# A change to a kernel

A Trainium2 kernel in raw Bass. Each change is traced through the code before it is run; then its result is given, and at the end why.

## The inputs

From the reference program:

~~~python
D_MODEL = 1024
BATCH = 1
SEQ = 256
DEPTH = 1
DEC_BATCH = 1
DEC_SEQ = 1024
PAST_LEN = 128
HEAD_DIM = 64
MIX_WIDTH = D_MODEL
ATTN_WIDTH = MIX_WIDTH // 2
GMLP_WIDTH = MIX_WIDTH - ATTN_WIDTH
N_ATTN_HEADS = ATTN_WIDTH // HEAD_DIM
N_GMLP_GROUPS = GMLP_WIDTH // HEAD_DIM
IN_PROJ_WIDTH = 3 * ATTN_WIDTH + 2 * GMLP_WIDTH
GMLP_CHUNK = 128
DILATED_BRANCHES = ((128, 1), (512, 4), (2048, 16))
ATTN_BLOCK = 64
N_REL_BUCKETS = 32
REL_MAX_DISTANCE = 1024
N_EXPERTS = 16
EC_CAPACITY_FACTOR = 2
D_FF_EXPERT = 2816
DEEPNORM_ALPHA = (2 * DEPTH) ** 0.25
DEEPNORM_BETA = (8 * DEPTH) ** -0.25
LN_EPS = 1e-5
kernel_name = 'hybrid_dilated_attn_gmlp_ec_moe_encoder'
_drawn_inputs = setup_inputs
def setup_inputs(seed: int = 0) -> dict:
    key = jax.random.key(seed)
    ks = jax.random.split(key, 20)
    f32 = jnp.float32
    nrm = lambda k, shape, s: jax.random.normal(k, shape, f32) * s
    return {
        'x_prompt': nrm(ks[0], (BATCH, SEQ, D_MODEL), 1.0),
        'x_sample': nrm(ks[1], (DEC_BATCH, DEC_SEQ, D_MODEL), 1.0),
        'rel_bias_table': nrm(ks[2], (N_REL_BUCKETS, N_ATTN_HEADS), 0.5),
        'w_in': nrm(ks[3], (DEPTH, D_MODEL, IN_PROJ_WIDTH), D_MODEL ** -0.5),
        'b_in': nrm(ks[4], (DEPTH, IN_PROJ_WIDTH), 0.02),
        'gmlp_ln_g': 1.0 + nrm(ks[5], (DEPTH, GMLP_WIDTH), 0.02),
        'gmlp_ln_b': nrm(ks[6], (DEPTH, GMLP_WIDTH), 0.02),
        'gmlp_w_s': nrm(ks[7], (DEPTH, N_GMLP_GROUPS, GMLP_CHUNK, GMLP_CHUNK), GMLP_CHUNK ** -0.5),
        'gmlp_b_s': 1.0 + nrm(ks[8], (DEPTH, N_GMLP_GROUPS, GMLP_CHUNK), 0.02),
        'w_out': nrm(ks[9], (DEPTH, MIX_WIDTH, D_MODEL), MIX_WIDTH ** -0.5 * DEEPNORM_BETA),
        'ln1_g': 1.0 + nrm(ks[10], (DEPTH, D_MODEL), 0.02),
        'ln1_b': nrm(ks[11], (DEPTH, D_MODEL), 0.02),
        'w_router': nrm(ks[12], (DEPTH, D_MODEL, N_EXPERTS), D_MODEL ** -0.5),
        'w_gate': nrm(ks[13], (DEPTH, N_EXPERTS, D_MODEL, D_FF_EXPERT), D_MODEL ** -0.5),
        'w_up': nrm(ks[14], (DEPTH, N_EXPERTS, D_MODEL, D_FF_EXPERT), D_MODEL ** -0.5),
        'w_down': nrm(ks[15], (DEPTH, N_EXPERTS, D_FF_EXPERT, D_MODEL), D_FF_EXPERT ** -0.5 * DEEPNORM_BETA),
        'ln2_g': 1.0 + nrm(ks[16], (DEPTH, D_MODEL), 0.02),
        'ln2_b': nrm(ks[17], (DEPTH, D_MODEL), 0.02),
    }
def setup_inputs(seed=0):
    import zlib
    import numpy as np
    out = dict(_drawn_inputs(seed))
    spreads = {}
    factors = {'b_in': 4.726,
     'gmlp_ln_g': 28.297,
     'gmlp_ln_b': 29.089,
     'gmlp_b_s': 32.613,
     'ln1_b': 2.676,
     'ln2_g': 8.137,
     'ln2_b': 8.21,
     'rel_bias_table': 5.874,
     'ln1_g': 2.688}
    for name, (base, spread) in spreads.items():
        noise = np.random.default_rng([zlib.crc32(name.encode()), seed]).standard_normal(out[name].shape)
        drawn = base * np.exp(spread * noise) if base else spread * noise
        out[name] = __import__('jax').numpy.asarray(drawn.astype(out[name].dtype))
    for name, factor in factors.items():
        out[name] = (out[name] * factor).astype(out[name].dtype)
    return out
~~~

## The kernel

This version passes the check below. Parts that the changes do not touch are left out, as marked.

~~~python
import math
from contextlib import ExitStack
import numpy as np
import concourse.bass as bass
from concourse import mybir
F32 = mybir.dt.float32
F32R = mybir.dt.float32r
U32 = mybir.dt.uint32
ALU = mybir.AluOpType
ACT = mybir.ActivationFunctionType
AX_X = mybir.AxisListType.X
P = 128
D = 1024
KT = D // P
L_PROMPT, L_SAMPLE = 256, 1024
TOKENS = L_PROMPT + L_SAMPLE
TILES = TOKENS // P
PT = L_PROMPT // P
HEADS, HD = 8, 64
AW = HEADS * HD
E_IN = 5 * AW
EXPERTS, FF = 16, 2816
FT = FF // P
CAP_P, CAP_S = 2 * L_PROMPT // EXPERTS, 2 * L_SAMPLE // EXPERTS
SLOTS = CAP_S + CAP_P
ALPHA = 2.0 ** 0.25
EPS = 1e-5
N_BUCKETS, MAX_DIST = 32, 1024
REL = 2 * L_SAMPLE
BIAS_W = L_SAMPLE - P + L_SAMPLE
MASKED = -1e30
CHUNK = 512
CHUNKS = [(c, min(CHUNK, FF - c)) for c in range(0, FF, CHUNK)]
NC = len(CHUNKS)
GU_UNITS = 44
UNITS = GU_UNITS + FT
RING = 16
SPLIT = 6
W_COLS = 256
UW = 1024
QUARTER = 256
FIN_RING = 4
def chunk_of(u):
    c = min(u // 8, NC - 1)
    nk = UW // CHUNKS[c][1]
    pair = (u - 8 * c) // 2
    return c, range(nk * pair, nk * pair + nk), u % 2
BATCH_ENDS = [7, 15, 23, 31, 39, 43, 51, 59, 65]
NB = len(BATCH_ENDS)
FIRST_OF_BATCH = {end - (end - ([-1] + BATCH_ENDS)[i]) + 1: i for i, end in enumerate(BATCH_ENDS)}
CHUNK_END = [8 * c + 7 for c in range(NC - 1)] + [GU_UNITS - 1]
TURN_AT = [8 * c + 15 for c in range(NC - 2)] + [47, 51]
XS_TURN_AT = 55
FIN_AT = range(20, 60, 4)
def relative_rows():
    rel = (L_SAMPLE - 1) - np.arange(REL)
    half = N_BUCKETS // 2
# ... lines 58 to 63 left out
    rows = np.zeros((N_BUCKETS + 1, REL), np.float32)
    rows[bucket, np.arange(REL)] = 1.0
    rows[N_BUCKETS] = np.where(count > 0, np.log(np.maximum(count, 1)), MASKED)
    return rows
def build(nc, a, outs):
# ... lines 69 to 71 left out
    x1_d = nc.dram_tensor("x1_rows", (TOKENS, D), F32, kind="Internal").ap()
    acc_d = nc.dram_tensor("acc_rows", (TOKENS, D), F32, kind="Internal").ap()
    rel_d = nc.dram_tensor("rel_bias", (HEADS, REL), F32, kind="Internal").ap()
    def token_rows(prompt, sample, t):
        return prompt[0, t * P:(t + 1) * P, :] if t < PT else sample[0, (t - PT) * P:(t - PT + 1) * P, :]
    with ExitStack() as ctx:
        def sem(name):
            return ctx.enter_context(nc.semaphore(name))
        psum = ctx.enter_context(nc.psum_tensor("banks", [P, 8, 512], F32))
        HI, LO = 0, 1
        def place(name, start, *shape, dt=F32):
            with ExitStack() as alone:
                if start:
                    alone.enter_context(nc.sbuf_tensor(name + "_below", [P, start], F32))
                return alone.enter_context(nc.sbuf_tensor(name, [P, *shape], dt))[(slice(None),) * (1 + len(shape))]
# ... lines 87 to 91 left out
        gm = place("gm", 32768, TILES, AW)
# ... lines 93 to 105 left out
        def q_tile(et):
            return qT_first[:, et, :] if et < 3 else qT_last[:, 0, :]
# ... lines 108 to 115 left out
        att = place("att", 20480, TILES, AW)
# ... lines 117 to 119 left out
        x_again = place("x_again", 16384, 2, D)
# ... lines 121 to 123 left out
        ax1 = place("ax1", 8192, 2, D)
        resid = place("resid", 10240, 2, D)
        x1 = place("x1", 12288, 2, D)
        x1T = place("x1T", 14336, 2, KT, P)
        aff_a = place("aff_rows", 18432, L_SAMPLE // 2)
        aff_b = place("aff_rows_next", 16384, L_SAMPLE // 2)
        top = place("top", 19456, 3, CAP_S)
        top_val, top_idx, top_idf = top[:, 0, :], top[:, 1, :].bitcast(U32), top[:, 2, :]
        aff = place("aff", 18944, 2, P)
# ... lines 133 to 159 left out
        id4 = place("quarter_rows", 17408, P)
# ... lines 161 to 163 left out
        ident = place("ident", 52480, P)
# ... lines 165 to 189 left out
        s_dch = sem("dve_chain")
# ... lines 191 to 193 left out
        s_wout, s_ln1, s_xa = sem("wout_in"), sem("ln1_in"), [sem(f"x_again{i}") for i in range(2)]
# ... lines 195 to 197 left out
        s_x1, s_ax1, s_x1st = sem("x1_ready"), sem("ax1_ready"), [sem(f"x1_stored{i}") for i in range(2)]
        s_x1T, s_x1Tc, s_log = sem("x1T_done"), sem("x1T_copied"), sem("logits_done")
        s_smx, s_sexp, s_aff, s_affT, s_affTc = (sem("logit_max"), sem("logit_exp"), sem("aff_ready"),
                                                 sem("affT_done"), sem("affT_copied"))
# ... lines 202 to 215 left out
        AHEAD = 2
# ... lines 217 to 224 left out
        CH = [(0, 512), (512, 512), (1024, 256)]
        BLOCKS = [("gv", 4 * AW), ("gu", 3 * AW), ("v", 2 * AW), ("k", AW), ("q", 0)]
        WUNITS = [(name, half, c + half * W_COLS) for name, c in BLOCKS for half in range(AW // W_COLS)]
        for name, half, _ in WUNITS:
# ... lines 229 to 241 left out
        unit_jobs = [1 + max(n for n, j in enumerate(jobs) if j[0] == name and
                             (j[1][0] // 2 == half if name in ("q", "k") else j[1][0] == half))
                     for name, half, _ in WUNITS]
        units = [(h, g, qt) for h in range(HEADS) for g in range(2)
                 for qt in range(PT if g == 0 else TILES - PT)]
        NU = len(units)
        glen = (L_PROMPT, L_SAMPLE)
        HU = NU // HEADS
        PIECES = [(0, L_PROMPT), (L_PROMPT, L_SAMPLE)]
        HIGH_STEPS = [(what, piece) for piece in range(2) for what in ("k again", "q", "k")]
        LOW_STEPS = [(what, piece) for piece in range(2) for what in ("q", "k")]
        gtile = (0, PT)
        def pair(e, c):
            first = (7 * e + c) % 3 * 2
            return first, first + 1
        def short_bank(e, c):
            return 6 + (7 * e + c) % 2
        def xs_banks(e):
            return *pair(e - 1, NC - 2), pair(e - 1, NC - 1)[1], short_bank(e - 1, NC - 1)
        block = ctx.enter_context(nc.Block())
        def unit_src(e, u):
            if u < GU_UNITS:
                c, ks, kind = chunk_of(u)
                c0, n = CHUNKS[c]
                return (w_gate, w_up)[kind][e, ks[0] * P:(ks[-1] + 1) * P, c0:c0 + n].rearrange("(k p) f -> p k f", p=P)
            return w_down[e, (u - GU_UNITS) * P:(u - GU_UNITS + 1) * P, :]
        def unit_dst(n):
            if n % UNITS < GU_UNITS:
                return raw[:, n % RING, :].rearrange("p (k f) -> p k f", k=len(chunk_of(n % UNITS)[1]))
            return raw[:, n % RING, :]
        @block.sync
        def _(sp):
            def load_win(n):
                if n >= 2:
                    sp.wait_ge(s_wl, n - 1)
                c = WUNITS[n][2]
                sp.dma_start(win_raw[:, n % 2], w_in[:, c:c + W_COLS].rearrange("(k p) f -> p k f", p=P)).then_inc(s_win[n % 2], 16)
            load_win(0)
            for t in range(TILES):
                sp.dma_start(x_rows[:, t], token_rows(a["x_prompt"], a["x_sample"], t)).then_inc(s_x[t], 16)
                if t == 5:
                    load_win(1)
# ... lines 284 to 300 left out
            def load_relT(h):
                if h >= 2:
                    sp.wait_ge(s_scored, 10 * (h - 1))
                src = bass.AP(tensor=rel_d.tensor, offset=h * REL, ap=[[1, P], [1, BIAS_W]])
                sp.dma_start(relT[:, h % 2, :], src).then_inc(s_relT[h % 2], 16)
            load_relT(0)
            load_relT(1)
            for i, name in enumerate(("ln1_g", "ln1_b")):
                sp.dma_start(ln1[:, i, :], a[name][0:1, :].to_broadcast([P, D])).then_inc(s_ln1, 16)
            sp.dma_start(wr, a["w_router"][0].rearrange("(k p) e -> p k e", p=P)).then_inc(s_ln1, 16)
            def load_x(t):
                if t >= 2:
                    sp.wait_ge(s_res, t - 1)
                sp.dma_start(x_again[:, t % 2], token_rows(a["x_prompt"], a["x_sample"], t)).then_inc(s_xa[t % 2], 16)
            for h in range(2, HEADS):
                load_relT(h)
            sp.wait_ge(s_sl, len(LOW_STEPS) * HEADS)
            sp.dma_start(wout[:, :, :], w_out.rearrange("(k p) f -> p k f", p=P)).then_inc(s_wout, 16)
            sp.wait_ge(s_qk, NU)
            load_x(0)
            load_x(1)
            for t in range(TILES):
                if t + 2 < TILES:
                    load_x(t + 2)
                sp.wait_ge(s_x1, t + 1)
                sp.dma_start(x1_d[t * P:(t + 1) * P, :], x1[:, t % 2]).then_inc(s_x1st[t % 2], 16)
                sp.wait_ge(s_ax1, t + 1)
                sp.dma_start(acc_d[t * P:(t + 1) * P, :], ax1[:, t % 2]).then_inc(s_x1st[t % 2], 16)
            for i in range(2):
                sp.wait_ge(s_x1st[i], 32 * (TILES // 2))
            for u in range(RING):
                if u == 12:
                    sp.wait_ge(s_x1T, TILES)
                if u == 14:
                    sp.wait_ge(s_log, TILES)
                sp.dma_start(unit_dst(u), unit_src(0, u)).then_inc(s_unit_in[u], 16)
            for i, name in enumerate(("ln2_g", "ln2_b")):
                sp.dma_start(ln2[:, i, :], a[name][0:1, :].to_broadcast([P, D])).then_inc(s_ln2, 16)
            for n in range(RING, EXPERTS * UNITS):
                e, u = divmod(n - RING, UNITS)
# ... lines 341 to 344 left out
        def _(pe):
# ... lines 346 to 348 left out
            def job(name):
                n = jn[0]
                assert jobs[n][0] == name
                if n >= 8:
                    eng, c = jobs[n - 8][2], freed[n - 8]
                    if c > waited[eng]:
                        pe.wait_ge(s_free[eng], c)
                        waited[eng] = c
                jn[0] += 1
                return psum[:, n % 8, :], jobs[n][1]
            def three_parts(out, w_of, x_of, first, last_one):
                for n, (wp, xp) in enumerate(((HI, HI), (HI, LO), (LO, HI))):
                    last = nc.tensor.matmul(out, w_of(wp), x_of(xp), start=first and n == 0, stop=last_one and n == 2)
                return last
            def turn_x(t):
                pe.wait_ge(s_x[t], 16)
                for i in range(2):
                    bank, _ = job("xT")
                    for k in range(4):
                        last = nc.tensor.transpose(bank[:, k * P:(k + 1) * P], x_rows[:, t, (4 * i + k) * P:(4 * i + k + 1) * P], ident)
                    last.then_inc(s_job, 1)
            def rows_unit(name, w, t):
                bank, _ = job(name)
                for k in range(KT):
                    last = three_parts(bank[:, 0:W_COLS], lambda p: x_parts[:, p, k, t * P:(t + 1) * P],
                                       lambda p: w[:, p, k, :], k == 0, k == KT - 1)
                last.then_inc(s_job, 1)
# ... lines 376 to 452 left out
                    nk = glen[g] // P
                    for kt in range(nk):
                        last = nc.tensor.matmul(psum[:, 6 + m % 2, 0:HD], probsT[:, m % 2, kt, :],
                                                v_rows[:, gtile[g] + kt, h * HD:(h + 1) * HD],
                                                start=kt == 0, stop=kt == nk - 1)
                    last.then_inc(s_pv, 1)
            pe.wait_ge(s_att, NU)
            pe.wait_ge(s_ln1, 48)
            def cat_transposes(t):
                if t >= 1:
                    pe.wait_ge(s_catTc, t)
                for k in range(KT):
                    src = (att if k < KT // 2 else gm)[:, t, k % (KT // 2) * P:(k % (KT // 2) + 1) * P]
                    last = nc.tensor.transpose(psum[:, k // 4, k % 4 * P:(k % 4 + 1) * P], src, ident)
                last.then_inc(s_catT, 1)
            def mix(t, j):
                if j == 0:
                    pe.wait_ge(s_catTc, t + 1)
                    if t >= 2:
                        pe.wait_ge(s_res, t - 1)
                for k in range(KT):
                    if t == 0 and j == 0:
                        pe.wait_ge(s_ol, k + 1)
                    last = three_parts(psum[:, 2 + 2 * (t % 2) + j, :], lambda p: catT[:, p, t % 2, k, :],
                                       lambda p: (wout_hi, wout_lo)[p][:, k, j * 512:(j + 1) * 512], k == 0, k == KT - 1)
                if j == 1:
                    last.then_inc(s_mix, 1)
            def x1_transposes(t):
                pe.wait_ge(s_x1, t + 1)
                if t >= 1:
                    pe.wait_ge(s_smx, t)
                    pe.wait_ge(s_sexp, t)
                if t >= 2:
                    pe.wait_ge(s_affTc, t - 1)
                for k in range(KT):
                    last = nc.tensor.transpose(psum[:, 6 + k // 4, k % 4 * P:(k % 4 + 1) * P], x1[:, t % 2, k * P:(k + 1) * P], ident)
                last.then_inc(s_x1T, 1)
            def logits(t):
                pe.wait_ge(s_x1Tc, t + 1)
                for k in range(KT):
                    last = nc.tensor.matmul(psum[:, 6, 0:EXPERTS], x1T[:, t % 2, k, :], wr[:, k, :], start=k == 0, stop=k == KT - 1)
                last.then_inc(s_log, 1)
            def aff_transpose(t):
                pe.wait_ge(s_aff, t + 1)
                if t >= 1:
                    pe.wait_ge(s_affTc, t)
                nc.tensor.transpose(psum[:, 7, 0:P], aff[:, t % 2, :], ident).then_inc(s_affT, 1)
            cat_transposes(0)
            for t in range(TILES + 1):
                if t < TILES:
                    mix(t, 0)
                if t >= 1:
                    x1_transposes(t - 1)
                if t + 1 < TILES:
                    cat_transposes(t + 1)
                if t < TILES:
                    mix(t, 1)
                if t >= 1:
                    logits(t - 1)
                if t >= 2:
                    aff_transpose(t - 2)
            aff_transpose(TILES - 1)
            pe.wait_ge(s_top, 1)
            nc.tensor.transpose(psum[:, 0, 0:80], top_val[0:80, :], ident[0:80, 0:80])
            nc.tensor.transpose(psum[:, 1, 0:80], top_idf[0:80, :], ident[0:80, 0:80])
            nc.tensor.transpose(psum[:, 2, 0:80], id4[0:80, :], ident[0:80, 0:80]).then_inc(s_topT, 1)
            def xs_transposes(e):
                banks = xs_banks(e)
                pe.wait_ge(s_gath, 16 * (e + 1))
                for k in range(KT):
                    last = nc.tensor.transpose(psum[:, banks[k // 4], k % 4 * P:(k % 4 + 1) * P], xs[:, k * P:(k + 1) * P], ident)
                if e % 4 == 0:
                    pe.wait_ge(s_gath_p, 16 * (e // 4 + 1))
                    for k in range(KT):
                        last = nc.tensor.transpose(psum[:, banks[2 + k // 4], k % 4 * P:(k % 4 + 1) * P], xs_p[:, k * P:(k + 1) * P], ident)
                last.then_inc(s_xsT, 1)
            pe.wait_ge(s_idx, 1)
            xs_transposes(0)
            def gate_up(e, u):
                c, ks, kind = chunk_of(u)
                n, slot, C = CHUNKS[c][1], (e * UNITS + u) % SPLIT, e * NC + c
                if ks[0] == 0 and kind == 0:
                    if c == 2 and e:
                        pe.wait_ge(s_ys, e)
                    elif c != 2 and C >= 3:
                        pe.wait_ge(s_hid, C - 2 if c > 2 else C - 1)
                        pe.wait_ge(s_hp, C - 2 if c > 2 else C - 1)
                out = psum[:, pair(e, c)[kind], 0:n]
                for i, k in enumerate(ks):
# ... lines 542 to 546 left out
            def short_gate_up(e, end):
                first = BATCH_ENDS[BATCH_ENDS.index(end) - 1] + 1 if end > 7 else 0
                for u in range(first, end + 1, 2):
# ... lines 550 to 553 left out
                    elif ks[0] == 0 and c != 1 and e * NC + c >= 2:
                        pe.wait_ge(s_mul_p, e * NC + c - 1 if c else e * NC)
                    for i, k in enumerate(ks):
                        for g in range(4):
# ... lines 558 to 562 left out
            def hidden_transposes(e, c):
                C, n = e * NC + c, CHUNKS[c][1]
                gate_bank, up_bank = pair(e, c)
                pe.wait_ge(s_mul, C + 1)
                pe.wait_ge(s_mul_p, C + 1)
                for i in range(n // P):
                    nc.tensor.transpose(psum[:, gate_bank, i * P:(i + 1) * P], hid[:, c % 2, i * P:(i + 1) * P], ident)
                nc.tensor.transpose(psum[0:n // 4, up_bank, 0:P], hid_p[:, c % 2, 0:n // 4], ident).then_inc(s_hT, 1)
            def down(e, f):
                slot = (e * UNITS + GU_UNITS + f) % SPLIT
# ... lines 573 to 583 left out
            def short_down(e, end):
                first = BATCH_ENDS[BATCH_ENDS.index(end) - 1] + 1 - GU_UNITS
                if first == 0:
                    pe.wait_ge(s_mul_p, e * NC + NC - 1)
                pe.wait_ge(s_hp, e * NC + (end - GU_UNITS) // 4 + 1)
                for f in range(first, end - GU_UNITS + 1):
                    for g in range(4):
                        last = nc.tensor.matmul(psum[32 * g:32 * g + 32, short_bank(e, NC), 0:QUARTER], h_short[:, f, :],
                                                raw[:, (e * UNITS + GU_UNITS + f) % RING, g * QUARTER:(g + 1) * QUARTER],
                                                start=f == 0, stop=f == FT - 1)
                last.then_inc(s_raw, 1)
            for e in range(EXPERTS):
                pe.wait_ge(s_xsL, e + 1)
                pe.wait_ge(s_xsP, e // 4 + 1)
                for u in range(UNITS):
# ... lines 599 to 605 left out
                    if u == XS_TURN_AT and e < EXPERTS - 1:
                        pe.wait_ge(s_hid, e * NC + NC - 1)
                        pe.wait_ge(s_hp, e * NC + (NC if (e + 1) % 4 == 0 else NC - 1))
                        pe.wait_ge(s_mul_p, e * NC + NC)
                        xs_transposes(e + 1)
# ... lines 611 to 613 left out
        def _(act):
# ... lines 615 to 617 left out
            def split_win(u):
                act.wait_ge(s_win[u % 2], 16 * (u // 2 + 1))
                if u >= 2:
                    act.wait_ge(s_job, unit_jobs[u - 2])
                nc.scalar.copy(win_parts[:, HI, u % 2], win_raw[:, u % 2]).then_inc(s_wh, 1)
            split_win(0)
            gel, unit = 0, 2
            for n, (name, arg, eng) in enumerate(jobs):
# ... lines 626 to 636 left out
                if name in ("gv", "gu"):
# ... lines 638 to 640 left out
                    if gel == 2 * TILES:
                        act.wait_ge(s_rel_out, 16)
                    nc.scalar.activation(dst, pre[gel % 2][:, 0:W_COLS], ACT.Gelu_apprx_tanh).then_inc(s_gelu, 1)
                    gel += 1
                if eng != "act":
# ... lines 646 to 650 left out
                else:
# ... lines 652 to 660 left out
                    nc.scalar.activation(dst, bank[:, 0:cn], ACT.Identity, bias=b,
                                         scale=HD ** -0.5 if name == "q" else 1.0).then_inc(s_free["act"], 1)
            def split_high(step):
                h, (what, piece) = step // len(HIGH_STEPS), HIGH_STEPS[step % len(HIGH_STEPS)]
                c0, cn = PIECES[piece]
                here, cols = slice(HD * (h % 2), HD * (h % 2) + HD), slice(c0, c0 + cn)
                there = slice(HD - HD * (h % 2), 2 * HD - HD * (h % 2))
                if h >= 2 and step % len(HIGH_STEPS) == 0:
                    act.wait_ge(s_qk, HU * (h - 1))
                src = (q_tile(h // 2) if what == "q" else kT[:, h // 2, :])[here, cols]
                dst = (q_parts if what == "q" else k_high)[there if what == "k again" else here, h % 2, cols]
                nc.scalar.copy(dst, src).then_inc(s_sh, 1)
            act.wait_ge(s_free["act"], sum(e == "act" for _, _, e in jobs))
            act.wait_ge(s_job, len(jobs))
            for step in range(len(HIGH_STEPS)):
                split_high(step)
            for n in range(NU + 2):
# ... lines 678 to 688 left out
                if n < NU:
                    L = glen[units[n][1]]
# ... lines 691 to 695 left out
            def cat_copy(t):
                act.wait_ge(s_catT, t + 1)
                if t >= 2:
                    act.wait_ge(s_mix, t - 1)
                nc.scalar.copy(catT[:, HI, t % 2], psum[:, 0:2, :].rearrange("p b (k c) -> p (b k) c", c=P)).then_inc(s_ch, 1)
# ... lines 701 to 725 left out
            def xs_copy(e):
                act.wait_ge(s_xsT, e + 1)
                banks = xs_banks(e)
                for b in range(2):
                    last = nc.scalar.copy(xs_parts[:, HI, 4 * b:4 * b + 4, :], psum[:, banks[b], :].rearrange("p (k c) -> p k c", k=4))
                last.then_inc(s_xsH, 1)
                if e % 4 == 0:
                    for b in range(2):
                        last = nc.scalar.copy(xs_short[:, 4 * b:4 * b + 4, :], psum[:, banks[2 + b], :].rearrange("p (k c) -> p k c", k=4))
                    last.then_inc(s_xsP, 1)
            def silu(e, c):
                n = CHUNKS[c][1]
                act.wait_ge(s_unit, e * UNITS + CHUNK_END[c] + 1)
                if e * NC + c >= 2:
                    act.wait_ge(s_mul, e * NC + c - 1)
                nc.scalar.activation(sg[:, c % 2, 0:n], psum[:, pair(e, c)[0], 0:n], ACT.Silu).then_inc(s_silu, 1)
            def silu_short(e, c):
                n4 = CHUNKS[c][1] // 4
                act.wait_ge(s_raw, e * NB + BATCH_ENDS.index(CHUNK_END[c]) + 1)
                if e * NC + c >= 2:
                    act.wait_ge(s_mul_p, e * NC + c - 1)
                nc.scalar.activation(sg_p[:, c % 2, 0:n4], psum[:, short_bank(e, c), 0:n4], ACT.Silu).then_inc(s_silu_p, 1)
            def hidden_high(e, c):
                f0, nf = CHUNKS[c][0] // P, CHUNKS[c][1] // P
                gate_bank, up_bank = pair(e, c)
                act.wait_ge(s_hT, e * NC + c + 1)
                nc.scalar.copy(h_parts[:, HI, f0:f0 + nf, :], psum[:, gate_bank, 0:nf * P].rearrange("p (f s) -> p f s", s=P)).then_inc(s_hh, 1)
                if nf == 4:
                    nc.scalar.copy(h_short[:, f0:f0 + 4, :],
                                   psum[:, up_bank, 0:P].rearrange("p (f s) -> p f s", s=CAP_P)).then_inc(s_hp, 1)
                else:
                    quarters = psum[0:64, up_bank, 0:P].rearrange("p (f i s) -> p f i s", i=2, s=CAP_P)
                    nc.scalar.copy(h_short[0:64, f0:f0 + 2, :], quarters[:, :, 0, :])
                    nc.scalar.copy(h_short[64:P, f0:f0 + 2, :], quarters[:, :, 1, :]).then_inc(s_hp, 1)
            def ys_rows(e):
                act.wait_ge(s_unit, e * UNITS + UNITS)
                if e:
                    act.wait_ge(s_scat, e * 32)
                for half in range(2):
                    nc.scalar.activation(ys[:, 512 * half:512 * half + 512], psum[:, pair(e, NC)[half], :], ACT.Copy, scale=gates[:, 0, e:e + 1])
            def ys_short(e):
                act.wait_ge(s_raw, e * NB + NB)
                nc.scalar.activation(ys_p, psum[:, short_bank(e, NC), 0:QUARTER], ACT.Copy, scale=gates[:, 1, e:e + 1]).then_inc(s_ys, 1)
            def normalise(i):
                act.wait_ge(s_frs, i + 1)
                nc.scalar.activation(fin[i % FIN_RING], fin[i % FIN_RING], ACT.Identity,
                                     bias=nmr[:, i:i + 1], scale=rstd[:, i:i + 1]).then_inc(s_norm, 1)
            def store(i):
                act.wait_ge(s_fin, i + 1)
                act.dma_start(token_rows(out_prompt, out_sample, i), fin[i % FIN_RING]).then_inc(s_out[i % FIN_RING], 16)
# ... lines 776 to 802 left out
        def _(dve):
            chain = [0]
            def link(ins):
                chain[0] += 1
                ins.then_inc(s_dch, 1)
                dve.wait_ge(s_dch, chain[0])
            nc.vector.memset(table[N_BUCKETS:N_BUCKETS + 1, :], 1.0).then_inc(s_table1, 1)
            def gmlp_stats(t):
                dve.wait_ge(s_gelu, TILES + t + 1)
                if t:
                    dve.wait_ge(s_stat, t)
                link(nc.vector.bn_stats(stats[:, 0, :], vn[:, t, :]))
                nc.vector.bn_aggr(mv[:, t, :], stats[:, 0, :]).then_inc(s_stat, 1)
            def gmlp_norm(t):
                dve.wait_ge(s_rstd, t + 1)
                link(nc.vector.scalar_tensor_tensor(vn[:, t, :], vn[:, t, :], mv[:, t, 0:1], gln_g, ALU.subtract, ALU.mult))
                nc.vector.scalar_tensor_tensor(vn[:, t, :], vn[:, t, :], rstd[:, t:t + 1], gln_b, ALU.mult, ALU.add).then_inc(s_vn, 1)
            def low(out, whole, high):
                return nc.vector.tensor_tensor(out, whole, high.bitcast(F32), ALU.subtract)
            def split_win(u):
                dve.wait_ge(s_wh, u + 1)
                low(win_parts[:, LO, u % 2], win_raw[:, u % 2], win_parts[:, HI, u % 2]).then_inc(s_wl, 1)
# ... lines 825 to 873 left out
            def split_low(step):
                h, (what, piece) = step // len(LOW_STEPS), LOW_STEPS[step % len(LOW_STEPS)]
                c0, cn = PIECES[piece]
                here, cols = slice(HD * (h % 2), HD * (h % 2) + HD), slice(c0, c0 + cn)
                there = slice(HD - HD * (h % 2), 2 * HD - HD * (h % 2))
                dve.wait_ge(s_sh, len(HIGH_STEPS) * h + HIGH_STEPS.index((what, piece)) + 1)
                if what == "q":
                    low(q_parts[there, h % 2, cols], q_tile(h // 2)[here, cols], q_parts[here, h % 2, cols]).then_inc(s_sl, 1)
                else:
                    low(k_low[here, h % 2, cols], kT[here, h // 2, cols], k_high[here, h % 2, cols]).then_inc(s_sl, 1)
# ... lines 884 to 888 left out
            for n in range(NU + 4):
# ... lines 890 to 892 left out
                if n < NU:
                    h, g, qt = units[n]
                    L = glen[g]
# ... lines 896 to 904 left out
                    link(nc.vector.tensor_tensor_reduce(out=scored[:, n % 2, 0:L], in0=src, in1=bias, scale=1.0, scalar=-3e38,
                                                        op0=ALU.add, op1=ALU.max, accum_out=mx[:, n % 4:n % 4 + 1]))
                    nc.vector.tensor_scalar(nmx[:, n % 4:n % 4 + 1], mx[:, n % 4:n % 4 + 1], -1.0, None, ALU.mult).then_inc(s_scored, 1)
                if n >= 4:
                    m = n - 4
# ... lines 910 to 914 left out
                    nc.vector.tensor_scalar(att[:, gtile[g] + qt, h * HD:(h + 1) * HD], psum[:, 6 + m % 2, 0:HD],
                                            rden[:, m % 2:m % 2 + 1], None,
                                            ALU.mult).then_inc(s_att, 1)
            def cat_low(t):
                dve.wait_ge(s_ch, t + 1)
                low(catT[:, LO, t % 2], psum[:, 0:2, :].rearrange("p b (k c) -> p (b k) c", c=P), catT[:, HI, t % 2]).then_inc(s_catTc, 1)
            def layer_norm_1(t):
                dve.wait_ge(s_mix, t + 1)
                dve.wait_ge(s_xa[t % 2], 16 * (t // 2 + 1))
                r = resid[:, t % 2]
                if t >= 2:
                    dve.wait_ge(s_x1, t - 1)
                link_res(nc.vector.scalar_tensor_tensor(r, x_again[:, t % 2], ALPHA, psum[:, 2 + 2 * (t % 2):4 + 2 * (t % 2), :]
                                                        .rearrange("p b c -> p (b c)"), ALU.mult, ALU.add), t)
                dve.wait_ge(s_stat, TILES + t)
                for i in range(2):
                    ins = nc.vector.bn_stats(stats[:, i, :], r[:, i * 512:(i + 1) * 512])
                link(ins)
                nc.vector.bn_aggr(mv[:, t, :], stats).then_inc(s_stat, 1)
                dve.wait_ge(s_rstd, TILES + t + 1)
                link(nc.vector.scalar_tensor_tensor(r, r, mv[:, t, 0:1], ln1_g, ALU.subtract, ALU.mult))
                if t >= 2:
                    dve.wait_ge(s_x1st[t % 2], 32 * (t // 2))
                    dve.wait_ge(s_ax1, t - 1)
                    dve.wait_ge(s_x1T, t - 1)
                nc.vector.scalar_tensor_tensor(x1[:, t % 2], r, rstd[:, t:t + 1], ln1_b, ALU.mult, ALU.add).then_inc(s_x1, 1)
            def link_res(ins, t):
                ins.then_inc(s_res, 1)
                dve.wait_ge(s_res, t + 1)
            def soft_max(t):
                dve.wait_ge(s_log, t + 1)
                if t:
                    dve.wait_ge(s_smx, t)
                link(nc.vector.reduce_max(lmx, psum[:, 6, 0:EXPERTS], AX_X))
                nc.vector.tensor_scalar(smx[:, t % 2:t % 2 + 1], lmx, -1.0, None, ALU.mult).then_inc(s_smx, 1)
            def soft_norm(t):
                dve.wait_ge(s_sexp, t + 1)
                if t >= 2:
                    dve.wait_ge(s_affT, t - 1)
                dve.wait_ge(s_aff, t) if t else dve.wait_ge(s_att, NU)
                link(nc.vector.reciprocal(rden[:, 0:1], ssum[:, t % 2:t % 2 + 1]))
                nc.vector.tensor_scalar(aff[:, t % 2, 0:EXPERTS], aff_e[:, t % 2], rden[:, 0:1], None, ALU.mult).then_inc(s_aff, 1)
            def aff_copy(t):
                dve.wait_ge(s_affT, t + 1)
                half, col = divmod(t - PT, 4) if t >= PT else (2, t)
                dst = aff_a[32 * half:32 * half + EXPERTS, col * P:(col + 1) * P]
                nc.vector.tensor_copy(dst, psum[0:EXPERTS, 7, 0:P]).then_inc(s_affTc, 1)
            dve.wait_ge(s_ln1, 48)
            cat_low(0)
            for k in range(KT):
                dve.wait_ge(s_oh, k + 1)
                if k >= 5:
                    dve.wait_ge(s_ol, k - 4)
                low(wout_lo[:, k, :], wout[:, k, :], wout_hi[:, k, :]).then_inc(s_ol, 1)
            dve.wait_ge(s_ol, KT)
            link(nc.vector.memset(aff, 0.0))
            link(nc.vector.memset(aff_a[0:80, :], -1.0))
            for t in range(TILES + 2):
                if t >= 3:
                    aff_copy(t - 3)
                if t + 1 < TILES:
                    cat_low(t + 1)
                if t < TILES:
                    layer_norm_1(t)
                if 0 <= t - 1 < TILES:
                    soft_max(t - 1)
                    soft_norm(t - 1)
            aff_copy(TILES - 1)
            dve.wait_ge(s_affTc, TILES)
            cur, nxt = aff_a, aff_b
            for i in range(CAP_S // 8):
                v8 = top_val[0:80, 8 * i:8 * i + 8]
                link(nc.vector.max(v8, cur[0:80, :]))
                nc.vector.max_index(top_idx[0:80, 8 * i:8 * i + 8], v8, cur[0:80, :])
                link(nc.vector.match_replace(nxt[0:80, :], v8, cur[0:80, :], -1.0))
                cur, nxt = nxt, cur
            link(nc.vector.memset(id4[0:80, :], 0.0))
            link(nc.vector.tensor_copy(top_idf[0:80, :], top_idx[0:80, :]))
            for g in range(4):
                if g:
                    nc.vector.tensor_copy(top_val[64:80, 32 * g:32 * g + 32], top_val[64:80, 0:32])
                nc.vector.tensor_scalar(id4[64:80, 32 * g:32 * g + 32], top_idf[64:80, 0:32], 4.0, float(g), ALU.mult, ALU.add)
            v1, i1, v2, i2 = top_val[0:EXPERTS, :], top_idf[0:EXPERTS, :], second[0:EXPERTS, 0, :], second[0:EXPERTS, 1, :]
            won = first_wins[0:EXPERTS, :]
            nc.vector.tensor_scalar(i2, top_idf[32:48, ::-1], float(L_PROMPT + L_SAMPLE // 2), None, ALU.add)
            nc.vector.tensor_scalar(i1, i1, float(L_PROMPT), None, ALU.add)
            link(nc.vector.tensor_copy(v2, top_val[32:48, ::-1]))
            nc.vector.tensor_tensor(won, v1, v2, ALU.is_ge)
            link(nc.vector.tensor_tensor(i1, i1, i2, ALU.subtract))
            nc.vector.tensor_tensor(v1, v1, v2, ALU.max)
            link(nc.vector.tensor_tensor(i1, i1, won, ALU.mult))
            nc.vector.tensor_tensor(i1, i1, i2, ALU.add).then_inc(s_top, 1)
            dve.wait_ge(s_topT, 1)
            for g in range(2):
# ... lines 1009 to 1012 left out
            for g in range(4):
                nc.vector.tensor_scalar(idx_four[32 * g:32 * g + 32, :], psum[32 * g:32 * g + 32, 2, 64 + g:80:4], -float(g), 0.25,
                                        ALU.add, ALU.mult)
            nc.vector.tensor_scalar(out_idx[:, 0:1], psum[:, 1, EXPERTS - 1:EXPERTS], -float(L_PROMPT), None, ALU.add).then_inc(s_idx, 1)
            def xs_low(e):
                dve.wait_ge(s_xsH, e + 1)
                for b in range(2):
                    ks = slice(4 * b, 4 * b + 4)
                    last = low(xs_parts[:, LO, ks, :], psum[:, xs_banks(e)[b], :].rearrange("p (k c) -> p k c", k=4), xs_parts[:, HI, ks, :])
                last.then_inc(s_xsL, 1)
            def hidden(e, c):
                n = CHUNKS[c][1]
                dve.wait_ge(s_silu, e * NC + c + 1)
                dve.wait_ge(s_unit, e * UNITS + CHUNK_END[c] + 1)
                if e * NC + c >= 2:
                    dve.wait_ge(s_hT, e * NC + c - 1)
                nc.vector.tensor_tensor(hid[:, c % 2, 0:n], sg[:, c % 2, 0:n], psum[:, pair(e, c)[1], 0:n], ALU.mult).then_inc(s_mul, 1)
            def hidden_short(e, c):
                n4 = CHUNKS[c][1] // 4
                dve.wait_ge(s_silu_p, e * NC + c + 1)
                nc.vector.tensor_tensor(hid_p[:, c % 2, 0:n4], sg_p[:, c % 2, 0:n4], psum[:, short_bank(e, c), n4:2 * n4], ALU.mult).then_inc(s_mul_p, 1)
            def hidden_low(e, c):
                f0, nf = CHUNKS[c][0] // P, CHUNKS[c][1] // P
                dve.wait_ge(s_hh, e * NC + c + 1)
                low(h_parts[:, LO, f0:f0 + nf, :], psum[:, pair(e, c)[0], 0:nf * P].rearrange("p (f s) -> p f s", s=P),
                    h_parts[:, HI, f0:f0 + nf, :]).then_inc(s_hid, 1)
            def final_stats(i):
                t = fin[i % FIN_RING]
                dve.wait_ge(s_acc[i % FIN_RING], 16 * (i // FIN_RING + 1))
                if i:
                    dve.wait_ge(s_fst, i)
                for j in range(2):
                    ins = nc.vector.bn_stats(fin_stats[:, j, :], t[:, j * 512:(j + 1) * 512])
                link(ins)
                nc.vector.bn_aggr(mv[:, i, :], fin_stats).then_inc(s_fst, 1)
            def final_bias(i):
                dve.wait_ge(s_gain, i + 1)
                t = fin[i % FIN_RING]
                nc.vector.tensor_tensor(t, t, ln2_b, ALU.add).then_inc(s_fin, 1)
            for e in range(EXPERTS):
                if e == 0:
                    xs_low(0)
                for u in range(UNITS):
# ... lines 1056 to 1068 left out
                    if e == EXPERTS - 1 and u - 8 in FIN_AT:
                        final_bias(FIN_AT.index(u - 8))
            def last_stats(rows, count, mv_t):
                for j in range(2):
                    ins = nc.vector.bn_stats(fin_stats[0:count, j, :], rows[0:count, j * 512:(j + 1) * 512])
                link(ins)
                link(nc.vector.bn_aggr(mv_t, fin_stats[0:count]))
                dve.sem_inc(s_fst, 1)
            def last_norm(rows, count, g):
                r = rows[0:count, :]
                link(nc.vector.scalar_tensor_tensor(r, r, mv[0:count, g, 0:1], ln2_g[0:count], ALU.subtract, ALU.mult))
                dve.wait_ge(s_frs, TILES + g + 1)
                nc.vector.scalar_tensor_tensor(r, r, rstd[0:count, g:g + 1], ln2_b[0:count], ALU.mult, ALU.add).then_inc(s_lfin, 1)
            dve.wait_ge(s_rows15, 32)
            dve.wait_ge(s_unit, EXPERTS * UNITS)
# ... lines 1084 to 1101 left out
        def _(pool):
            chain = [0]
            def link(ins):
                chain[0] += 1
                ins.then_inc(s_pool, 1)
                pool.wait_ge(s_pool, chain[0])
            nc.gpsimd.memset(ident, 0.0).then_inc(s_ident, 1)
            link(nc.gpsimd.memset(half_neg, -0.5))
            pool.wait_ge(s_ident, 1)
            nc.gpsimd.affine_select(out=ident, in_=ident, compare_op=ALU.not_equal, fill=1.0, base=0,
                                    pattern=[[-1, P]], channel_multiplier=1).then_inc(s_ident, 1)
            def rstds(lo, hi):
                for n in range(lo, hi):
                    t = n % TILES
                    pool.wait_ge(s_stat, n + 1)
                    if n:
                        pool.wait_ge(s_rstd, n)
                    link(nc.gpsimd.tensor_scalar(veps, mv[:, t, 1:2], EPS, None, ALU.add))
                    nc.gpsimd.tensor_tensor(rstd[:, t:t + 1], veps, half_neg, ALU.pow).then_inc(s_rstd, 1)
            rstds(0, 2 * TILES)
            acc_q = acc_d.rearrange("t (q c) -> (t q) c", q=4)
            def rows_at(g, e, count):
                return bass.IndirectOffsetOnAxis(ap=idx[0:count, g, e:e + 1], axis=0)
            def gather(e):
                pool.indirect_dma_start(xs, None, x1_d, rows_at(0, e, P)).then_inc(s_gath, 16)
                if e % 4 == 0:
                    pool.indirect_dma_start(xs_p, None, x1_d,
                                            bass.IndirectOffsetOnAxis(ap=idx_four[:, e // 4:e // 4 + 1], axis=0)).then_inc(s_gath_p, 16)
            for i in range(2):
                pool.wait_ge(s_x1st[i], 32 * (TILES // 2))
            pool.wait_ge(s_idx, 1)
            gather(0)
            pool.wait_ge(s_xsT, 1)
            gather(1)
            for e in range(EXPERTS - 1):
                pool.wait_ge(s_ys, e + 1)
                pool.indirect_dma_start(acc_d, rows_at(0, e, P), ys, None, compute_op=ALU.add).then_inc(s_scat, 16)
                pool.indirect_dma_start(acc_q, rows_at(2, e, P), ys_p, None, compute_op=ALU.add).then_inc(s_scat, 16)
                pool.wait_ge(s_scat, e * 32 + 32)
                pool.wait_ge(s_xsT, e + 2)
                if e < EXPERTS - 2:
                    gather(e + 2)
            pool.indirect_dma_start(xs, None, acc_d, rows_at(0, EXPERTS - 1, P)).then_inc(s_rows15, 16)
            pool.indirect_dma_start(rows_p, None, acc_q, rows_at(2, EXPERTS - 1, P)).then_inc(s_rows15, 16)
            def fetch(i):
                pool.dma_start(fin[i % FIN_RING], acc_d[i * P:(i + 1) * P, :]).then_inc(s_acc[i % FIN_RING], 16)
            def final_rstd(n, t, rows):
                pool.wait_ge(s_fst, n + 1)
                if n:
                    pool.wait_ge(s_frs, n)
                link(nc.gpsimd.tensor_scalar(veps[0:rows], mv[0:rows, t, 1:2], EPS, None, ALU.add))
                return nc.gpsimd.tensor_tensor(rstd[0:rows, t:t + 1], veps[0:rows], half_neg[0:rows], ALU.pow)
# ... lines 1154 to 1156 left out
            for i in range(TILES):
                t = fin[i % FIN_RING]
                link(final_rstd(i, i, P))
                nc.gpsimd.tensor_scalar(nmr[:, i:i + 1], mv[:, i, 0:1], rstd[:, i:i + 1], -1.0, ALU.mult, ALU.mult).then_inc(s_frs, 1)
                pool.wait_ge(s_norm, i + 1)
                nc.gpsimd.tensor_tensor(t, t, ln2_g, ALU.mult).then_inc(s_gain, 1)
                if 2 <= i < TILES - FIN_RING + 2:
                    pool.wait_ge(s_out[(i - 2) % FIN_RING], 16 * ((i - 2) // FIN_RING + 1))
                    fetch(i - 2 + FIN_RING)
            final_rstd(TILES, 0, CAP_S).then_inc(s_frs, 1)
            final_rstd(TILES + 1, 1, CAP_P).then_inc(s_frs, 1)
            for i in range(FIN_RING):
                pool.wait_ge(s_out[i], 16 * ((TILES - i + FIN_RING - 1) // FIN_RING))
# ... lines 1170 to 1174 left out
NAMES = ["x_prompt", "x_sample", "rel_bias_table", "w_in", "b_in", "gmlp_ln_g", "gmlp_ln_b", "gmlp_w_s", "gmlp_b_s",
         "w_out", "ln1_g", "ln1_b", "w_router", "w_gate", "w_up", "w_down", "ln2_g", "ln2_b"]
def kernel(**inputs):
# ... lines 1178 to 1182 left out
    for name in NAMES + list(constants):
        x = constants[name] if name in constants else np.ascontiguousarray(inputs[name])
        arrays["in_" + name] = x
        aps[name] = nc.dram_tensor("in_" + name, x.shape, mybir.dt.from_np(x.dtype), kind="ExternalInput").ap()
    outs = [nc.dram_tensor(n, (1, length, D), F32, kind="ExternalOutput").ap()
# ... lines 1188 to 1192 left out
~~~

## The check

Each version is built for the chip and then run in the instruction-level simulator with its race detector on. The run must end, and the outputs must be finite and agree with the reference within bounds. A version can fail by a data race, a semaphore race, a deadlock, NaN or inf, wrong values, a read of memory that it has not written, or a refusal by the build. The simulator fills memory that was never written with NaN and refuses most reads of bytes that still belong to an earlier tile. The race detector takes semaphore waits and drains, with what follows from them, as order. Queue order serves between TensorE's matmuls and transposes, except in the row-tile case below; on another engine it does not order a compute instruction's write after an earlier compute instruction's read, whatever the distance. It also counts as data races, when nothing orders them, two engines on one PSUM bank and 32-partition quadrant, reads included; two matmuls from different row tiles of one tiling mode into one bank and quadrant; and two Pool instructions in which different Q7 cores both read or both write the same 16 partitions, the cores being counted from each operand's start partition. A wait on an engine's compute instruction covers its earlier compute instructions. Most reads of SBUF or PSUM bytes last written under another tensor's name are refused, padding included.

## Change 1, to the kernel above

~~~diff
--- before.py
+++ after.py
@@ -251,6 +251,8 @@
         HIGH_STEPS = [(what, piece) for piece in range(2) for what in ("k again", "q", "k")]
         LOW_STEPS = [(what, piece) for piece in range(2) for what in ("q", "k")]
         gtile = (0, PT)
+        def tile_at(i):
+            return (i + PT) % TILES
         def pair(e, c):
             first = (7 * e + c) % 3 * 2
             return first, first + 1
@@ -311,7 +313,7 @@
             def load_x(t):
                 if t >= 2:
                     sp.wait_ge(s_res, t - 1)
-                sp.dma_start(x_again[:, t % 2], token_rows(a["x_prompt"], a["x_sample"], t)).then_inc(s_xa[t % 2], 16)
+                sp.dma_start(x_again[:, t % 2], token_rows(a["x_prompt"], a["x_sample"], tile_at(t))).then_inc(s_xa[t % 2], 16)
             for h in range(2, HEADS):
                 load_relT(h)
             sp.wait_ge(s_sl, len(LOW_STEPS) * HEADS)
@@ -323,9 +325,10 @@
                 if t + 2 < TILES:
                     load_x(t + 2)
                 sp.wait_ge(s_x1, t + 1)
-                sp.dma_start(x1_d[t * P:(t + 1) * P, :], x1[:, t % 2]).then_inc(s_x1st[t % 2], 16)
+                rows = slice(tile_at(t) * P, (tile_at(t) + 1) * P)
+                sp.dma_start(x1_d[rows, :], x1[:, t % 2]).then_inc(s_x1st[t % 2], 16)
                 sp.wait_ge(s_ax1, t + 1)
-                sp.dma_start(acc_d[t * P:(t + 1) * P, :], ax1[:, t % 2]).then_inc(s_x1st[t % 2], 16)
+                sp.dma_start(acc_d[rows, :], ax1[:, t % 2]).then_inc(s_x1st[t % 2], 16)
             for i in range(2):
                 sp.wait_ge(s_x1st[i], 32 * (TILES // 2))
             for u in range(RING):
@@ -462,7 +465,7 @@
                 if t >= 1:
                     pe.wait_ge(s_catTc, t)
                 for k in range(KT):
-                    src = (att if k < KT // 2 else gm)[:, t, k % (KT // 2) * P:(k % (KT // 2) + 1) * P]
+                    src = (att if k < KT // 2 else gm)[:, tile_at(t), k % (KT // 2) * P:(k % (KT // 2) + 1) * P]
                     last = nc.tensor.transpose(psum[:, k // 4, k % 4 * P:(k % 4 + 1) * P], src, ident)
                 last.then_inc(s_catT, 1)
             def mix(t, j):
@@ -482,8 +485,8 @@
                 if t >= 1:
                     pe.wait_ge(s_smx, t)
                     pe.wait_ge(s_sexp, t)
-                if t >= 2:
-                    pe.wait_ge(s_affTc, t - 1)
+                if t >= 1:
+                    pe.wait_ge(s_affTc, t)
                 for k in range(KT):
                     last = nc.tensor.transpose(psum[:, 6 + k // 4, k % 4 * P:(k % 4 + 1) * P], x1[:, t % 2, k * P:(k + 1) * P], ident)
                 last.then_inc(s_x1T, 1)
@@ -501,6 +504,8 @@
             for t in range(TILES + 1):
                 if t < TILES:
                     mix(t, 0)
+                if t >= 2:
+                    aff_transpose(t - 2)
                 if t >= 1:
                     x1_transposes(t - 1)
                 if t + 1 < TILES:
@@ -509,8 +514,6 @@
                     mix(t, 1)
                 if t >= 1:
                     logits(t - 1)
-                if t >= 2:
-                    aff_transpose(t - 2)
             aff_transpose(TILES - 1)
             pe.wait_ge(s_top, 1)
             nc.tensor.transpose(psum[:, 0, 0:80], top_val[0:80, :], ident[0:80, 0:80])
@@ -956,7 +959,7 @@
                 nc.vector.tensor_scalar(aff[:, t % 2, 0:EXPERTS], aff_e[:, t % 2], rden[:, 0:1], None, ALU.mult).then_inc(s_aff, 1)
             def aff_copy(t):
                 dve.wait_ge(s_affT, t + 1)
-                half, col = divmod(t - PT, 4) if t >= PT else (2, t)
+                half, col = divmod(t, 4)
                 dst = aff_a[32 * half:32 * half + EXPERTS, col * P:(col + 1) * P]
                 nc.vector.tensor_copy(dst, psum[0:EXPERTS, 7, 0:P]).then_inc(s_affTc, 1)
             dve.wait_ge(s_ln1, 48)
@@ -968,32 +971,50 @@
                 low(wout_lo[:, k, :], wout[:, k, :], wout_hi[:, k, :]).then_inc(s_ol, 1)
             dve.wait_ge(s_ol, KT)
             link(nc.vector.memset(aff, 0.0))
+            link(nc.vector.memset(top[0:80], 0.0))
             link(nc.vector.memset(aff_a[0:80, :], -1.0))
-            for t in range(TILES + 2):
-                if t >= 3:
-                    aff_copy(t - 3)
+            lists = (aff_a, aff_b)
+            def top_round(i, rows):
+                cur, nxt = lists[i % 2], lists[(i + 1) % 2]
+                v8 = top_val[0:rows, 8 * i:8 * i + 8]
+                link(nc.vector.max(v8, cur[0:rows, :]))
+                nc.vector.max_index(top_idx[0:rows, 8 * i:8 * i + 8], v8, cur[0:rows, :])
+                link(nc.vector.match_replace(nxt[0:rows, :], v8, cur[0:rows, :], -1.0))
+            LONG = TILES - PT
+            for t in range(TILES):
+                if t >= 2:
+                    aff_copy(t - 2)
                 if t + 1 < TILES:
                     cat_low(t + 1)
-                if t < TILES:
-                    layer_norm_1(t)
-                if 0 <= t - 1 < TILES:
+                if t == TILES - 1:
+                    for i in range(3):
+                        top_round(i, 48)
+                layer_norm_1(t)
+                if t >= 1:
                     soft_max(t - 1)
                     soft_norm(t - 1)
+            aff_copy(TILES - 2)
+            for i in range(3, 6):
+                top_round(i, 48)
+            soft_max(TILES - 1)
+            top_round(6, 48)
+            soft_norm(TILES - 1)
+            for i in range(7, 9):
+                top_round(i, 48)
             aff_copy(TILES - 1)
+            for i in range(9, 12):
+                top_round(i, 48)
             dve.wait_ge(s_affTc, TILES)
-            cur, nxt = aff_a, aff_b
-            for i in range(CAP_S // 8):
-                v8 = top_val[0:80, 8 * i:8 * i + 8]
-                link(nc.vector.max(v8, cur[0:80, :]))
-                nc.vector.max_index(top_idx[0:80, 8 * i:8 * i + 8], v8, cur[0:80, :])
-                link(nc.vector.match_replace(nxt[0:80, :], v8, cur[0:80, :], -1.0))
-                cur, nxt = nxt, cur
+            for i in range(12, CAP_S // 8):
+                top_round(i, 80)
             link(nc.vector.memset(id4[0:80, :], 0.0))
             link(nc.vector.tensor_copy(top_idf[0:80, :], top_idx[0:80, :]))
+            mine = slice(CAP_S - CAP_P, CAP_S)
             for g in range(4):
-                if g:
-                    nc.vector.tensor_copy(top_val[64:80, 32 * g:32 * g + 32], top_val[64:80, 0:32])
-                nc.vector.tensor_scalar(id4[64:80, 32 * g:32 * g + 32], top_idf[64:80, 0:32], 4.0, float(g), ALU.mult, ALU.add)
+                if g < 3:
+                    nc.vector.tensor_copy(top_val[64:80, 32 * g:32 * g + 32], top_val[64:80, mine])
+                nc.vector.tensor_scalar(id4[64:80, 32 * g:32 * g + 32], top_idf[64:80, mine], 4.0, float(g), ALU.mult, ALU.add)
+            nc.vector.tensor_copy(top_idf[64:80, 0:CAP_P], top_idf[64:80, mine])
             v1, i1, v2, i2 = top_val[0:EXPERTS, :], top_idf[0:EXPERTS, :], second[0:EXPERTS, 0, :], second[0:EXPERTS, 1, :]
             won = first_wins[0:EXPERTS, :]
             nc.vector.tensor_scalar(i2, top_idf[32:48, ::-1], float(L_PROMPT + L_SAMPLE // 2), None, ALU.add)
~~~

### Trace

1. The diff, hunk by hunk.
- `tile_at(i)` = (i + 2) % 10. Positions 0..7 become token tiles 2..9 (sample), and positions 8, 9 become tiles 0, 1 (prompt).
- `load_x`: source row tile only. The slot `t % 2` and its semaphore are unchanged.
- Stores to `x1_d` and `acc_d`: destination rows only.
- `cat_transposes`: source tile of `att` and `gm`.
- `x1_transposes`: the wait on `s_affTc` rises from t-1 to t, from t = 1 on. Banks 6 and 7.
- PE loop: `aff_transpose(t - 2)` moves from the end of the trip to before `x1_transposes(t - 1)`. Bank 7.
- `aff_copy`: `divmod(t, 4)` gives the row group and columns in `aff_a`.
- DVE: new memset of `top[0:80]`; `top_round`; copies one trip earlier; top-k rounds spread over trip 9 and the tail; 48 rows, then 80; prompt winners sit in columns 96..127 (`mine`).

2. Token order. At t = 0, `load_x(0)` reads tile 2, `cat_transposes(0)` takes tile 2, and the stores go to rows 256..383. At t = 7 all are tile 9; at t = 9 all are tile 1, rows 128..255. The ten row slices cover 0..1279 once. Slots and counts stay by position, so each `s_x1st` still ends at 5 × 32 = 160. The gathers run after those waits. This is consistent.

3. Where `aff_copy` puts rows. t = 0..3 gives partitions 0..15, columns 0..511; t = 4..7 gives partitions 32..47; t = 8, 9 give partitions 64..79, columns 0..255. The other columns of 64..79 hold -1 from `memset(aff_a[0:80, :], -1.0)`. This matches the later constants: +256 for rows 0..15 and +256+512 for rows 32..47.

4. Does the moved PE order deadlock? At t = 2, PE does `mix(2, 0)`, then `aff_transpose(0)`, which waits for `s_aff` 1. That is `soft_norm(0)` in DVE trip 1, fed by `logits(0)` in PE trip 1. `x1_transposes(1)` then waits for `s_affTc` 1, given by `aff_copy(0)` at the head of DVE trip 2, whose `s_affT` 1 has just been raised. `cat_low(3)`, next on DVE, needs `cat_transposes(3)`, later in PE trip 2.
A middle trip, t = 5, has the same shape. At t = 10, `aff_transpose(8)` needs `soft_norm(8)` in DVE trip 9, and `x1_transposes(9)` needs `aff_copy(8)`, written after the loop as `aff_copy(TILES - 2)`. Then `logits(9)` feeds `soft_max(9)`, and `aff_transpose(9)` waits for `soft_norm(9)`. No cycle appears. Some ACT lines are left out; the old PE code already demanded `s_sexp` t at this point, so exp had to precede it there.

5. Bank 7. `aff_transpose(t-2)` overwrites what `x1_transposes(t-2)` left there; `logits(t-2)` had waited for `s_x1Tc` t-1, so the copy out is done. `x1_transposes(t-1)` follows only after `s_affTc` t-1, which is `aff_copy(t-2)` reading bank 7. The final `aff_transpose(9)` follows `logits(9)` and its `s_x1Tc` 10. Bank 6 keeps its `s_smx` and `s_sexp` waits. No conflict here.

6. `aff_b` under `x_again`. `aff_b` covers words 16384..16895, inside slot 0 of `x_again` (16384..17407). Round 0 in trip 9 writes it before `layer_norm_1(9)`. Trip 9 uses slot 1 (17408..18431). The last load into slot 0 is t = 8, awaited by `layer_norm_1(8)`, and its read closes with `dve.wait_ge(s_res, t + 1)` in `link_res`. Safe, and `aff_b` is written before each read of it. `id4` at 17408 is written after `layer_norm_1(9)` has passed its own `s_res` wait.

7. The first read of `aff_a` in the new schedule. `top_round(0, 48)` starts with `nc.vector.max(v8, cur[0:rows, :])`, reading `aff_a[0:48, 0:512]`. Which write last touched it, and what orders the two? DVE trip 8 does `aff_copy(6)`, `cat_low(9)`, `layer_norm_1(8)`, `soft_max(7)`, `soft_norm(7)`. Its later linked instructions cover `aff_copy(6)`.
Trip 9 does `aff_copy(7)`: `dve.wait_ge(s_affT, 8)`, then divmod(7, 4) = (1, 3), so `tensor_copy` writes `aff_a[32:48, 384:512]` and raises `s_affTc` to 8. Then `if t + 1 < TILES` is 10 < 10, false, so there is no `cat_low`. Then `t == TILES - 1` holds, and `max` is the very next DVE instruction.

8. Is there a wait between them? `aff_copy` ends with `.then_inc(s_affTc, 1)` and is not wrapped in `link`. `top_round` opens with no wait. `link` waits only after `max` itself. The one DVE wait on `s_affTc`, `dve.wait_ge(s_affTc, TILES)`, now stands after round 11; in the old order it stood between all the copies and the first `max`.
The wait on `s_affT` 8 is for the PE producer and precedes the copy. So partitions 32..47, columns 384..511 are written and then read by adjacent DVE instructions with nothing ordering them. The Trainium skill's VectorE page says that the drain does not make a same-engine read after write safe, having measured a stale tail of the tile just written; a semaphore or an intervening operation is what removes it. Here neither is present.

9. Other copies. `aff_copy(8)` and `aff_copy(9)` write partitions 64..79, while rounds 0..11 touch 0..47 only. Round 12 reads 0..79 after `s_affTc` 10, with `cur = aff_a`, since round 11 wrote `aff_a[0:48]`. Those prompt rows are thus intact. Rounds 12..15 fill columns 96..127, exactly `mine`.

10. `top` tail. Columns 0..95 of partitions 48..79 are zeros from the linked memset, so the `max` writes and the conversion to `top_idf` meet written bytes. Copies for g = 0..2 write columns 0..95 from 96..127, disjoint. `id4` reads `top_idf[64:80, mine]`; the last copy writes 0..31, disjoint from it. PE waits for `s_top`, which covers them. What lived at word 19456 before the early memset is partly in lines left out, so that is not judged.

11. Weighing. Tile order, row groups, PE order, banks and the prompt columns hold. The one fault is step 8: the SBUF read after write of `aff_a[32:48, 384:512]` on VectorE, present on every schedule because the instructions are adjacent on one queue. In queue-order simulation the values would likely still be right, so the expected failure is the race report. The doubt is whether the detector counts a read after write within one VectorE queue; the check gives waits and drains as order, and neither stands here. The forecast is a data race on `aff_a`.

Verdict before the run: it fails with a data race (chance of passing: 14 in 100).

### Result

The version failed with a data race.

~~~text
RaceCondition: Single-core race (core 0)
READ(aff_rows) without proper synchronization with prior op WRITE(aff_rows) which is DVE instruction #704, but this READ is only synchronized with DVE instructions through #703.
Prior Instruction I-26590 : DVE TensorCopy wait:S[affT_done]>=8 out=[dt.float32@aff_rows_set+16768:[[512, 16], [1, 128]]] in=[dt.float32@banks_set+3584:[[4096, 16], [1, 128]]]  update:S[affT_copied]++1
Current Instruction I-26591 : DVE Max out=[dt.float32@top_set:[[384, 48], [1, 8]]] in=[dt.float32@aff_rows_set:[[512, 48], [1, 512]]]  update:S[dve_chain]++1
~~~

## Trying a fix

Step 8 already found it: `DVE TensorCopy` I-26590 (DVE #704, `affT_done`>=8) is `aff_copy(7)`, and I-26591 `DVE Max` is round 0, ordered only through #703. The repair must wait for `s_affTc` 8 before that `max`; only `aff_copy(7)` is adjacent to a round reading its rows.

~~~diff
--- before.py
+++ after.py
@@ -988,4 +988,5 @@
                     cat_low(t + 1)
                 if t == TILES - 1:
+                    dve.wait_ge(s_affTc, TILES - 2)
                     for i in range(3):
                         top_round(i, 48)
~~~

In trip 9 exactly eight copies, `aff_copy(0)` to `aff_copy(7)`, have been issued, so the wait for 8 completes and orders all of them before round 0. No other engine has to advance, so no deadlock is added. Later copies write partitions 64 to 79, which are read only from round 12, behind the wait for 10. The remaining risk is a hidden fault in the later rounds, the prompt columns or left-out index lines, none of which this run reached. Chance of passing: 88 in 100.

The patched version passed the check.

The run confirms the added wait and shows no second fault; the patched version was not run on a chip. The patch cures the fault: when the first `max` is issued, eight copies have been issued, so the wait for 8 covers `aff_copy(7)` and none of the change is taken back. The order it adds is that this `max` comes after the copy has completed. Waiting on `s_affTc` inside `aff_copy`, after its `tensor_copy`, would also do, with more waits.

## Why change 1 failed

The deciding rule is the check's, and the first run bears it out: on VectorE only waits and drains order a write before a later read, however close the two stand on one queue. In the passing kernel `dve.wait_ge(s_affTc, TILES)` stood between all the copies and the first `max`.

On a chip (not run), the Trainium skill's VectorE page says the drain alone does not protect such a read. Its held-instruction model, however, delays `max` until earlier Vector work finishes, because its output starts in quadrant 0 and the copy's output started in quadrant 1. By that model only the checker objects.

The trace in hindsight. Steps 7 and 8 hold and decided the case. Step 11's doubt, whether a read after a write within the VectorE queue is counted, is settled: it is. Step 8 applied the stale-read warning without testing the held-instruction model, which bears on the chip though not on the check. Step 4 leaned partly on left-out ACT lines, and step 10 left the earlier use of the bytes at word 19456 open; the patch does not touch that memset, and the patched version passed.

To carry over. When work on VectorE is split up and moved ahead of a collecting semaphore wait, check for every early read that a wait or a drain, or what follows from one, covers the newest write of those bytes on the same engine, here the last `aff_copy` before the first `max`.
